# A change to a kernel

A Trainium2 kernel in raw Bass. Each change is traced through the code before it is run; then its result is given, and at the end why.

## The inputs

From the reference program:

~~~python
D_MODEL = 1024
BATCH = 1
SEQ = 512
DEPTH = 2
DEC_BATCH = 1
DEC_SEQ = 64
PAST_LEN = 256
CHUNK = 64
Q_BLOCK = 128
N_EVEN = (DEPTH + 1) // 2
N_ODD = DEPTH // 2
DEEP_ALPHA = (2.0 * DEPTH) ** 0.25
DEEP_BETA = (8.0 * DEPTH) ** -0.25
EPS = 1e-6
D_FF = 2816
GDN_H = 4
GDN_DK = 128
GDN_DV = 128
GDN_CONV = 4
GDN_QKV = GDN_H * (2 * GDN_DK + GDN_DV)
MLA_H = 4
MLA_NOPE = 128
MLA_ROPE = 64
MLA_V = 128
MLA_Q_LORA = 256
MLA_KV_LORA = 128
MLA_SCALE = (MLA_NOPE + MLA_ROPE) ** -0.5
ROPE_THETA = 10000.0
OFF_Z = GDN_QKV
OFF_B = OFF_Z + GDN_H * GDN_DV
OFF_A = OFF_B + GDN_H
OFF_QA = OFF_A + GDN_H
OFF_KVA = OFF_QA + MLA_Q_LORA
IN_COLS = OFF_KVA + MLA_KV_LORA + MLA_ROPE
MIX_OUT = GDN_H * GDN_DV + MLA_H * MLA_V
S5_M = 16
S5_G = D_MODEL // S5_M
S5_P = 64
kernel_name = 'hybrid_streaming_gdn_mla_s5'
~~~

The reference program's inputs, by name, type and shape:

~~~text
x_prompt: float32 [1, 512, 1024]
x_sample: float32 [1, 64, 1024]
c_prompt: float32 [1, 1024]
c_sample: float32 [1, 1024]
cache_mla_latent: float32 [1, 1, 256, 128]
cache_mla_krope: float32 [1, 1, 256, 64]
state_gdn: float32 [1, 1, 4, 128, 128]
state_gdn_conv: float32 [1, 1, 3, 1536]
state_s5_re: float32 [1, 1, 64, 64]
state_s5_im: float32 [1, 1, 64, 64]
w_ada: float32 [2, 1024, 9216]
b_ada: float32 [2, 9216]
ln_g: float32 [2, 3, 1024]
ln_b: float32 [2, 3, 1024]
w_ff_in: float32 [2, 2, 1024, 5632]
w_ff_out: float32 [2, 2, 2816, 1024]
w_mix_in: float32 [1, 1024, 2504]
gdn_conv_w: float32 [1, 4, 1536]
gdn_a_log: float32 [1, 4]
gdn_dt_bias: float32 [1, 4]
gdn_norm_w: float32 [1, 128]
mla_q_norm: float32 [1, 256]
mla_w_q_b: float32 [1, 256, 768]
mla_kv_norm: float32 [1, 128]
mla_w_kv_b: float32 [1, 128, 1024]
w_mix_out: float32 [1, 1024, 1024]
s5_lambda_re: float32 [1, 64, 64]
s5_lambda_im: float32 [1, 64, 64]
s5_log_dt: float32 [1, 64]
s5_b_re: float32 [1, 64, 64, 16]
s5_b_im: float32 [1, 64, 64, 16]
s5_c_re: float32 [1, 64, 16, 64]
s5_c_im: float32 [1, 64, 16, 64]
s5_d: float32 [1, 1024]
s5_w_glu: float32 [1, 1024, 1024]
s5_w_out: float32 [1, 1024, 1024]
~~~

## The kernel

This version passes the check below. Parts that the changes do not touch are left out, as marked.

~~~python
from contextlib import ExitStack
import numpy as np
import concourse.bass as bass
from concourse import mybir
F32 = mybir.dt.float32
F32R = mybir.dt.float32r
ALU = mybir.AluOpType
ACT = mybir.ActivationFunctionType
AX = mybir.AxisListType
P = 128
D = 1024
KD = D // P
SEQ, DEC = 512, 64
TOKENS = SEQ + DEC
HALF = TOKENS // 2
# ... lines 16 to 37 left out
QT = 12
# ... lines 39 to 42 left out
C_EPS = 0
C_CONV = 1
C_NORMW = C_CONV + QT * CONV
# ... lines 46 to 52 left out
C_HPI = C_OEPS + 1
C_LNS = C_HPI + 1
C_LNB = C_LNS + 1
NCOLS = C_LNB + 1
# ... lines 57 to 60 left out
OUTS = {"y": (P, KD, TOKENS), "conv_p": (P, QT, 3), "conv_s": (P, QT, 3), "gdn_p": (P, HEADS, P),
# ... lines 62 to 67 left out
def halves(ap):
    return ap.rearrange("p (a t) -> p a t", a=2)
class Chain:
    def __init__(self, eng, sem):
        self.eng, self.sem, self.n = eng, sem, 0
    def step(self, ins):
        self.n += 1
        ins.then_inc(self.sem, 1)
        self.eng.wait_ge(self.sem, self.n)
def trunk(nc, i, o):
# ... lines 78 to 106 left out
    ident = re("ident", [P, P])
# ... lines 108 to 116 left out
    cols = re("cols", [P, NCOLS])
# ... lines 118 to 145 left out
    def pair(n, width=HALF):
        return ps[:, 2 * n:2 * n + 2, 0:width]
# ... lines 148 to 230 left out
        for n_, (w, mv) in enumerate(((wh, mh), (wh, ml), (wl, mh))):
# ... lines 232 to 236 left out
        for n_, (w, mv) in enumerate(((wh, mh), (wh, ml), (wl, mh))):
# ... lines 238 to 247 left out
    def product(pe, name, b, tiles, kk, mov_hi, mov_lo, ready=None, lead=0):
# ... lines 249 to 256 left out
        for m_ in range(tiles):
            bank = pair(2 * (b % 2) + m_)
            first_k = (lead + 1 - m_) // 2
            if lead % 2 and m_ == 0:
                for a in range(2):
                    three_half(pe, bank[:, a, :], wh[:, 0, m_, :], wl[:, 0, m_, :],
                               halves(hi(0))[:, a, :], halves(lo(0))[:, a, :], True, False)
            for k in range(first_k, kk):
                if ready is not None and m_ == 0:
                    ready(k)
                mm = three(pe, bank, wh[:, k, m_, :], wl[:, k, m_, :], halves(hi(k)), halves(lo(k)),
# ... lines 268 to 270 left out
    def half_step(pe, g, b, tiles, kk, hi, lo, a, k):
        wh, wl = weights(g, tiles, kk)
        for m_ in range(tiles):
            mm = three_half(pe, pair(2 * (b % 2) + m_)[:, a, :], wh[:, k, m_, :], wl[:, k, m_, :],
                            halves(hi(k))[:, a, :], halves(lo(k))[:, a, :], k == 0, k == kk - 1)
# ... lines 276 to 299 left out
    def tail(pe, name, n, kk, mov_hi, mov_lo):
# ... lines 301 to 311 left out
        for b in range(2):
            for k in range(kk):
                step = b * kk + k
                if step == 2:
                    late_mean(pe, n, 0)
                for t in squares.get(step, ()):
                    square_sum(pe, n, 0, t)
                if step == 14:
# ... lines 320 to 346 left out
    def ffn_scalar(act, f):
        for s, (j0, n) in enumerate(SEGS):
            g0 = first[f"in{f}{s}"]
            for b in range(n):
                split_hi(act, g0 + b + 2)
                act.wait_ge(s_blk, g0 + b + 1)
                act.activation(halves(sg[:, b % 2, :]), pair(2 * (b % 2)), ACT.Silu).then_inc(s_sg, 1)
# ... lines 354 to 360 left out
    def ffn_vector(dve, f):
        site = (0, 2, 3, 5)[f]
        stages = s5_parameter_stages_vector(dve) if f == 2 else {}
        for s, (j0, n) in enumerate(SEGS):
            g0, h0 = first[f"in{f}{s}"], FT * f + j0
            for b in range(n):
                split_lo(dve, g0 + b + 2)
                dve.wait_ge(s_sg, h0 + b + 1)
                dve.tensor_tensor(halves(hf[:, b % 2, :]), pair(2 * (b % 2) + 1), halves(sg[:, b % 2, :]),
# ... lines 370 to 390 left out
    def residual_part(dve, site, b, lo, hi, st):
        a = lo // HALF
        return dve.scalar_tensor_tensor(out=x[:, b, lo:hi], in0=pair(2 * (b % 2))[:, a, lo - a * HALF:hi - a * HALF],
# ... lines 394 to 413 left out
    def mean_of_sum(pe, n, a):
        pe.wait_ge(s_ts, SUM_STEPS * n + (SUM_STEPS if a == 0 else SUM_STEPS - 1))
        pe.matmul(pair(1)[:, a, :], mean_w[:, :], tile_sum(n)[:, a * HALF:a * HALF + HALF], start=True, stop=False)
    def mean_tile(pe, k, a):
        return pe.matmul(pair(1)[:, a, :], mean_w[:, :], half(x, k, a), start=False, stop=k == KD - 1)
# ... lines 419 to 436 left out
    def quad_sums(a):
        return pair(3)[:, a, 0:QW]
    def spread_rstd(a):
        return pair(3, 512)[:, a, P:P + HALF]
    def rstd_spread(pe, n, a):
        rstd = ln_tiles(n)[2]
        pe.wait_ge(s_ri, 2 * n + a + 1)
        for j in range(QUADS):
            m = pe.matmul(spread_rstd(a)[:, QW * j:QW * j + QW], ident[:, 32 * j:32 * j + 1].broadcast_to([P, P]),
# ... lines 446 to 449 left out
    def ln_scalar(act, name, n):
        g_next = done(name)
        sq, ln_std, _ = ln_tiles(n)
        for a in range(2):
            if a == 0 or n != 3:
                split_hi(act, g_next + a)
            if a == 0:
                act.activation(sqrt_table[:, :], cols[:, C_EPS:C_EPS + 1], ACT.Sqrt)
# ... lines 458 to 463 left out
            act.activation(ln_std[:, a, 0:QW], quad_sums(a), ACT.Sqrt,
                           bias=cols[:, C_EPS:C_EPS + 1]).then_inc(s_std, 1)
# ... lines 466 to 471 left out
            for k in range(KD):
                act.wait_ge(s_nrm, ln_count(n, a, k))
                act.activation(half(x, k, a), half(x, k, a), ACT.Identity, scale=ln_g[:, n, k:k + 1],
                               bias=ln_b[:, n, k:k + 1]).then_inc(s_x, 1)
# ... lines 476 to 482 left out
    def s5_u_scalar(act, a, g_next):
        def u_part(a, k):
            lo, hi = (0, HALF) if a == 0 else (HALF, SEQ)
            act.wait_ge(s_nrm, ln_count(3, a, k))
            act.activation(uf[:, k, lo:hi], x[:, k, lo:hi], ACT.Identity, scale=u_scale[:, 4, k, 0:1],
                           bias=u_shift[:, 4, k, 0:1]).then_inc(s_uf, 1)
# ... lines 489 to 502 left out
    def u_scalar(act, n, a):
        act.wait_ge(s_sv, n + 1)
        lo, hi = (0, HALF) if a == 0 else (HALF, SEQ)
        for k in range(KD):
            if n:
                act.wait_ge(s_nrm, ln_count(n - 1, a, k))
            act.activation(u_full(n)[:, k, lo:hi], x[:, k, lo:hi], ACT.Identity, scale=u_scale[:, n, k, 0:1],
                           bias=u_shift[:, n, k, 0:1]).then_inc(s_uf, 1)
# ... lines 511 to 544 left out
    def ln_vector(dve, name, n):
# ... lines 546 to 553 left out
        for a in range(2):
            dve.wait_ge(s_mean, 2 * n + a + 1)
            for k in range(KD):
                dve.tensor_tensor(half(x, k, a), half(x, k, a), pair(1)[:, a, :], ALU.subtract).then_inc(s_cen, 1)
# ... lines 558 to 583 left out
    def ada_product(dve, w, t, st, n):
        flat = mod[:, :, :, :].rearrange("p c k b -> p (c k) b")
        ts = slice(t, t + 1) if isinstance(t, int) else bass.ds(t, 1)
# ... lines 587 to 612 left out
    def ada_load(pool, u0, u1, part):
        def body(v, fresh=False):
            for r in range(2):
# ... lines 616 to 618 left out
                ts = slice(t, t + 2) if isinstance(v, int) else bass.ds(t, 2)
                pool.dma_start(ada_w[:, r, :, :], i["w_ada"][:, ts, :]).then_inc(s_ada_w[r], 16)
        if part == 0:
# ... lines 622 to 642 left out
    def with_bias(dve, c, src):
        bias = b_ada[:, c, :].rearrange("p (k b) -> p k b", b=1).broadcast_to([P, KD, 2])
        return dve.tensor_tensor(mod[:, c, :, :], src, bias, ALU.add)
# ... lines 646 to 660 left out
    def gate_vector(dve, n):
        dve.wait_ge(s_ada_t, 2 * KD * (3 * n + 1))
        chains["dve"].step(with_bias(dve, 3 * n + 2, mod[:, 3 * n + 2, :, :]))
        w = 1.0 if n % 3 == 1 else 0.5
        chains["dve"].step(dve.tensor_scalar(res_gate[:, n, :, :], mod[:, 3 * n + 2, :, :], 1.0, w / ALPHA,
                                             ALU.add, ALU.mult))
    def scale_vector(dve, n):
        link = chains["dve"].step
# ... lines 669 to 678 left out
        g = ln_g[:, n - 1, :].rearrange("p (k b) -> p k b", b=1).broadcast_to([P, KD, 2])
        b = ln_b[:, n - 1, :].rearrange("p (k b) -> p k b", b=1).broadcast_to([P, KD, 2])
# ... lines 681 to 685 left out
    xp = ra("xp", [P, QT, PADW])
# ... lines 687 to 694 left out
    rm, rn = (rows_b(n, [P, TOKENS]) for n in ("rm", "rn"))
# ... lines 696 to 698 left out
    rr = Region(A0 + 20480, A0 + QT * PADW * 4)
    rows, t1, gcum = (rr(n, [P, TOKENS]) for n in ("rows", "t1", "gcum"))
    rt2 = Region(E1, TOP)
    qkv = rt2("qkv", [P, QT, TOKENS])
# ... lines 703 to 705 left out
    sqm = nc.alloc_sbuf_tensor_at("sqm", [P, 2, TOKENS], F32, offset=E1 + QT * TOKENS * 4)
# ... lines 707 to 718 left out
    places = (E1 + QT * TOKENS * 4, E1 + QT * TOKENS * 4 + BYTES, RM0, RM0 + BYTES, KV0, A0 + 20480, A0 + 20480 + BYTES)
# ... lines 720 to 730 left out
    ostd, oinv = (ru3(n, [P, TOKENS]) for n in ("ostd", "oinv"))
    rm2 = Region(A0, A0 + QT * PADW * 4)
# ... lines 733 to 744 left out
    ra3 = Region(A0 + QT * PADW * 4, W0)
# ... lines 746 to 751 left out
    s_conv = sem("conv_step")
# ... lines 753 to 762 left out
    s_gv = sem("gate_vector_step")
# ... lines 764 to 809 left out
    def late_pair(ti):
        return pair(ti % 2)
# ... lines 812 to 816 left out
    def mix_in_tensor(pe):
# ... lines 818 to 821 left out
        for ti in range(LATE_TILES):
# ... lines 823 to 830 left out
            for k in range(KD):
                mm = three(pe, late_pair(ti), wh[:, k, m_, :], wl[:, k, m_, :], halves(hi(k)), halves(lo(k)),
# ... lines 833 to 845 left out
    def mix_in_scalar(act):
# ... lines 847 to 850 left out
        def conv_silu(t):
            act.wait_ge(s_conv, 4 * t + 4)
# ... lines 853 to 855 left out
        for b in range(LATE):
# ... lines 857 to 860 left out
            for m_ in range(2):
                last = evacuate(pair(2 * (b % 2) + m_), 2 * b + m_)
# ... lines 863 to 866 left out
        for ti in range(LATE_TILES):
# ... lines 868 to 873 left out
            else:
                act.activation(halves(MIX_TILES[ti - 4]), late_pair(ti), ACT.Copy).then_inc(s_lt, 1)
# ... lines 876 to 886 left out
            if ti == 6:
                gates_first(act)
            if ti == 7:
                gates_softplus(act)
            if ti == 8:
                for n_ in range(8, 11):
                    norm_square(act, n_)
            if ti == 9:
                norm_std(act, 1)
            if ti == 10:
                gates_second(act)
    def mix_in_vector(dve):
        wait_u(dve, 1)
        dve.memset(xp[:, :, 0:3], 0.0).then_inc(s_pad, 1)
        dve.wait_ge(s_pad, 1)
        dve.wait_ge(s_mc, 16)
        W = PADW - 3
        def conv(t):
            if t >= 2:
                dve.wait_ge(s_qkv, t - 1)
            for a in range(CONV):
                wcol = cols[:, C_CONV + 4 * t + a:C_CONV + 4 * t + a + 1]
                if a:
                    dve.wait_ge(s_conv, 4 * t + a)
                    ins = dve.scalar_tensor_tensor(out=ctmp[:, t % 2, 0:W], in0=xp[:, t, a:a + W],
                                                   scalar=wcol, in1=ctmp[:, t % 2, 0:W],
                                                   op0=ALU.mult, op1=ALU.add)
                else:
                    ins = dve.tensor_scalar(ctmp[:, t % 2, 0:W], xp[:, t, 0:W], wcol, None, ALU.mult)
                ins.then_inc(s_conv, 1)
        for b in range(LATE):
            split_lo(dve, g_in + b + 2)
            dve.wait_ge(s_evac, g_in + b + 1)
            for m_ in range(2):
                conv(2 * b + m_)
        for b in range(LATE, 6):
            split_lo(dve, g_in + b + 2)
            for m_ in range(2):
                ti = 2 * (b - LATE) + m_
                dve.wait_ge(s_lt, ti + 1)
                conv(2 * b + m_)
        split_lo(dve, g_in + 8)
        norm_start(dve)
        norm_inverse(dve, 0)
        split_lo(dve, g_in + 9)
        for j in range(4):
            norm_apply(dve, j)
        split_lo(dve, g_in + 10)
        for j in range(4, 6):
            norm_apply(dve, j)
        gates_decay(dve)
        norm_apply(dve, 6)
        norm_inverse(dve, 1)
        split_lo(dve, g_in + 11)
        gates_last(dve)
        for j in range(7, 10):
            norm_apply(dve, j)
        norms_vector(dve)
    def norm_source(n_):
        return qkv[:, n_, :] if n_ < 8 else kvraw[:, :] if n_ == 10 else qa[:, n_ - 8, :]
    def norm_buffer(n_):
        return sqn[:, n_ % 2, :] if n_ < 8 or n_ == 10 else sqm[:, n_ - 8, :]
    def norm_square(act, n_):
        if n_ < 8:
            act.wait_ge(s_qkv, n_ + 1)
        else:
            act.wait_ge(s_lt, 8)
            act.wait_ge(s_qkv, QT)
        if 2 <= n_ < 8:
            act.wait_ge(s_nss, n_ - 1)
        if n_ == 10:
            act.wait_ge(s_nss, 8)
        act.activation(norm_buffer(n_), norm_source(n_), ACT.Square).then_inc(s_nsq, 1)
    def norm_sum(pe, n_):
        pe.wait_ge(s_nsq, n_ + 1)
        j = n_ if n_ < 8 else (0, 0, 1)[n_ - 8]
        for a in range(2):
            m = pe.matmul(pair(2)[0:16, a, :], onecol[:, 15 - j:31 - j], halves(norm_buffer(n_))[:, a, :],
                          start=n_ in (0, 8), stop=n_ in (7, 10))
        m.then_inc(s_nss, 1)
# ... lines 967 to 981 stand in the diff
    def norm_spread(pe, j):
        pe.wait_ge(s_rn, 1 if j < 8 else 2)
        if j >= 2:
# ... lines 985 to 994 stand in the diff
        spread = pair(SPREAD_PAIR[j])
        if j < 8:
            ins = dve.tensor_tensor(halves(qkv[:, j, :]), halves(qkv[:, j, :]), spread, ALU.mult)
        elif j == 8:
            for m_ in range(2):
                ins = dve.scalar_tensor_tensor(out=halves(qa[:, m_, :]), in0=halves(qa[:, m_, :]),
                                               scalar=cols[:, C_QN + m_:C_QN + m_ + 1], in1=spread,
                                               op0=ALU.mult, op1=ALU.mult)
        else:
            ins = dve.scalar_tensor_tensor(out=halves(ckv[:, 0:TOKENS]), in0=halves(kvraw[:, :]),
                                           scalar=cols[:, C_KVN:C_KVN + 1], in1=spread,
                                           op0=ALU.mult, op1=ALU.mult)
        ins.then_inc(s_ru, 1)
    def gates_first(act):
        step = lambda ins, n_: (ins.then_inc(s_ga, 1), act.wait_ge(s_ga, n_))
        act.wait_ge(s_gv, 1)
        step(act.activation(rows[0:4, :], misc[64:68, :], ACT.Sigmoid), 1)
        step(act.activation(t1[0:4, :], misc[96:100, :], ACT.Identity, bias=cols[96:100, C_DT:C_DT + 1]), 2)
        step(act.activation(t2[0:4, :], t1[0:4, :], ACT.Abs), 3)
    def gates_softplus(act):
        step = lambda ins, n_: (ins.then_inc(s_ga, 1), act.wait_ge(s_ga, n_))
        step(act.activation(t2[0:4, :], t2[0:4, :], ACT.Exp, scale=-1.0), 4)
        step(act.activation(t2[0:4, :], t2[0:4, :], ACT.Ln, bias=1.0), 5)
        step(act.activation(cols[0:4, C_ALOG:C_ALOG + 1], cols[0:4, C_ALOG:C_ALOG + 1], ACT.Exp), 6)
    def gates_second(act):
        step = lambda ins, n_: (ins.then_inc(s_ga, 1), act.wait_ge(s_ga, n_))
        act.wait_ge(s_gv, 5)
        step(act.activation(rows[32:36, :], gcum[0:4, :], ACT.Copy), 7)
        step(act.activation(t3[0:4, :], gcum[0:4, :], ACT.Exp), 8)
        step(act.activation(rows[96:100, :], t1[0:4, :], ACT.Exp), 9)
# ... lines 1025 to 1033 stand in the diff
        dve.scalar_tensor_tensor(out=t1[0:4, :], in0=t1[0:4, :], scalar=0.0, in1=t2[0:4, :], op0=ALU.max,
                                 op1=ALU.add).then_inc(s_gv, 1)
        dve.wait_ge(s_gv, 3)
        chains["dve"].step(dve.tensor_scalar(t1[0:4, :], t1[0:4, :], cols[0:4, C_ALOG:C_ALOG + 1], -1.0, ALU.mult,
                                             ALU.mult))
        dve.tensor_tensor_scan(gcum[0:4, :], rm[0:4, :], t1[0:4, :], 0.0, ALU.mult, ALU.add).then_inc(s_gv, 1)
        dve.wait_ge(s_gv, 4)
        g3 = gcum[0:4, :].rearrange("p (c t) -> p c t", t=CH)
        dve.tensor_tensor(t1[0:4, :].rearrange("p (c t) -> p c t", t=CH),
                          g3[:, :, CH - 1:CH].broadcast_to([4, 9, CH]), g3, ALU.subtract).then_inc(s_gv, 1)
    def gates_last(dve):
        dve.wait_ge(s_ga, 9)
        dve.tensor_tensor(rows[64:68, :], rows[0:4, :], t3[0:4, :], ALU.mult).then_inc(s_gv, 1)
    def norms_vector(dve):
        dve.wait_ge(s_ct, 1)
        dve.tensor_copy(ctok[:, 0:4, :], ps[:, 0, :].rearrange("p (b c) -> p b c", b=4))
        dve.tensor_copy(ctok[0:64, 4, :], ps[0:64, 1, 0:P]).then_inc(s_col, 1)
        dve.wait_ge(s_ru, 10)
        dve.wait_ge(s_col, 1)
    def norms_tensor(pe):
        pe.wait_ge(s_gv, 6)
        pe.wait_ge(s_ru, 10)
        pe.wait_ge(s_lt, LATE_TILES)
        for b, t0, n_ in BLK:
            m = pe.transpose(ps[0:n_, b // 4, (b % 4) * P:(b % 4) * P + P], rows[:, t0:t0 + n_], ident[:, :])
        m.then_inc(s_ct, 1)
    def bank(n_, rows_=P, width=P):
        return ps[0:rows_, n_, 0:HEADS * P].rearrange("p (h c) -> p h c", h=HEADS)[:, :, 0:width]
    PAIRS_OF_BLOCKS = [BLK[0:2], BLK[2:4], BLK[4:5]]
    LEVELS = 6
    def level_banks(w):
        return (5, 6, 7) if w == 0 else (0, 1, 2)
    def scan_beside(j, lv):
        return 4 * (j - 1) + lv - 1 if j and lv <= 4 else None
    def block_of_chunk_done(eng, c):
        b = c // 2
        eng.wait_ge(s_bd[b % 2], b // 2 + 1)
    def gdn_tensor(pe):
        def gram(b, t0, n_):
            w, j = b % 2, b // 2
            if w:
                pe.wait_ge(s_de[0], 3 * j + 2)
                pe.wait_ge(s_cm[0], LEVELS * j + 1)
            elif j:
                pe.wait_ge(s_bd[0], j)
# ... lines 1079 to 1086 stand in the diff
            m.then_inc(s_g1[w], 1)
            if w:
                pe.wait_ge(s_xz[0], LEVELS * j + 1)
            for h in range(HEADS):
                m = pe.matmul(bank(2, n_, n_)[:, h, :], k(h), q(h), start=True, stop=True)
            m.then_inc(s_g1[w], 1)
            if w:
                pe.wait_ge(s_kv[0], j + 1)
            for i_, f in ((3, k), (4, v)):
                for h in range(HEADS):
                    m = pe.transpose(bank(i_, n_)[:, h, :], f(h), ident[:, :])
                m.then_inc(s_g1[w], 1)
            keep_warm(pe, 7, 6)
        def first_product(b, n_, lv):
            w, j = b % 2, b // 2
            zi, cm = sets[w][4], sets[w][6]
            pe.wait_ge(s_cm[w], LEVELS * j + lv + 1)
            if lv:
                pe.wait_ge(s_xz[w], LEVELS * j + lv)
            elif w:
                pe.wait_ge(s_de[w], 3 * j + 2)
            for h in range(HEADS):
                m = pe.matmul(bank(level_banks(w)[0], n_, n_)[:, h, :], cm[0:n_, h, 0:n_],
                              zi[0:n_, h, 0:n_] if lv else ident[0:n_, 0:n_], start=True, stop=True)
            m.then_inc(s_y[w], 1)
        def updates(b, n_, lv):
            w, j = b % 2, b // 2
            xi, ys = sets[w][3], sets[w][5]
            pe.wait_ge(s_ys[w], (LEVELS - 1) * j + lv)
            for h in range(HEADS):
                m = pe.matmul(bank(level_banks(w)[1], n_, n_)[:, h, :], xi[0:n_, h, 0:n_], ys[0:n_, h, 0:n_],
                              start=True, stop=True)
            if lv < LEVELS - 1:
                for h in range(HEADS):
                    m = pe.matmul(bank(level_banks(w)[2], n_, n_)[:, h, :], ys[0:n_, h, 0:n_],
                                  xi[0:n_, h, 0:n_], start=True, stop=True)
            m.then_inc(s_zx[w], 1)
        def solution(b, n_, paired):
            w, j = b % 2, b // 2
            kp, vp, zi = sets[w][0], sets[w][1], sets[w][4]
            if j:
                pe.wait_ge(s_st, 4 * j + 1)
                pe.wait_ge(s_oc, 4 * j)
            pe.wait_ge(s_xz[w], LEVELS * (j + 1))
            pe.wait_ge(s_kv[w], j + 1)
            if w:
                pe.wait_ge(s_bd[0], j + 1)
            elif paired:
                pe.wait_ge(s_kv[1], j + 1)
            for h in range(HEADS):
                m = pe.matmul(bank(3, n_)[:, h, :], zi[0:n_, h, 0:n_], vp[0:n_, h, :], start=True, stop=True)
            for h in range(HEADS):
                m = pe.matmul(bank(4, P, n_)[:, h, :], kp[0:n_, h, :], zi[0:n_, h, 0:n_], start=True, stop=True)
            m.then_inc(s_uw[w], 1)
        pe.wait_ge(s_col, 1)
        for j, blocks in enumerate(PAIRS_OF_BLOCKS):
            for b, t0, n_ in blocks:
                gram(b, t0, n_)
                first_product(b, n_, 0)
            for lv in range(1, LEVELS):
                c = scan_beside(j, lv)
                for b, t0, n_ in blocks:
                    first_product(b, n_, lv)
                if len(blocks) == 1 and lv == LEVELS - 1:
                    keep_warm(pe, 1, 5)
                if c is not None:
                    if lv == 1:
                        pe.wait_ge(s_kv[blocks[-1][0] % 2], j + 1)
                    chunk_state(pe, c)
                for b, t0, n_ in blocks:
                    updates(b, n_, lv)
                if c is not None:
                    chunk_output(pe, c)
                if len(blocks) == 1:
                    keep_warm(pe, 1, 3 if lv < LEVELS - 1 else 5)
            for b, t0, n_ in blocks:
                solution(b, n_, len(blocks) == 2)
    def gdn_scalar(act):
        def keyed(b, n_):
            w, j = b % 2, b // 2
# ... lines 1167 to 1171 left out
            for h in range(HEADS):
                act.activation(kp[0:n_, h, :], bank(3, n_)[:, h, :], ACT.Copy, scale=col(2, h))
            for h in range(HEADS):
                act.activation(kd[0:n_, 4 * b + h, :], bank(3, n_)[:, h, :], ACT.Copy, scale=col(3, h))
            act.wait_ge(s_g1[w], 5 * j + 5)
            for h in range(HEADS):
                ins = act.activation(vp[0:n_, h, :], bank(4, n_)[:, h, :], ACT.Copy, scale=col(0, h))
            ins.then_inc(s_kv[w], 1)
        act.wait_ge(s_col, 1)
        for j_, blocks in enumerate(PAIRS_OF_BLOCKS):
            for b, t0, n_ in blocks:
# ... lines 1183 to 1189 left out
                act.activation(ys[:, :, 0:n_], bank(0, P, n_), ACT.Exp).then_inc(s_de[w], 1)
# ... lines 1191 to 1193 left out
            for lv in range(1, LEVELS):
                for b, t0, n_ in blocks:
# ... lines 1196 to 1199 left out
                    act.activation(sets[w][5][0:n_, :, 0:n_], bank(level_banks(w)[0], n_, n_),
# ... lines 1201 to 1203 left out
            for b, t0, n_ in blocks:
                w, j = b % 2, b // 2
                act.wait_ge(s_uw[w], j + 1)
                act.activation(uv[0:n_, 4 * b:4 * b + 4, :], bank(3, n_), ACT.Copy)
                act.activation(wt[:, 4 * b:4 * b + 4, 0:n_], bank(4, P, n_), ACT.Copy).then_inc(s_bd[w], 1)
    def gdn_vector(dve):
        link = chains["dve"].step
        mask = lambda m_, n_: masks[0:n_, m_:m_ + 1, 0:n_].broadcast_to([n_, HEADS, n_])
        def scaled(b, t0, n_):
# ... lines 1213 to 1218 left out
            for h in range(HEADS):
                ins = dve.tensor_scalar(dl[0:n_, h, 0:n_], bank(0, n_, n_)[:, h, :], col(1, h), 0.0, ALU.subtract,
                                        ALU.max)
            ins.then_inc(s_dx[w], 1)
            for h in range(HEADS):
                ins = dve.tensor_scalar(pt[0:n_, 4 * b + h, 0:n_], bank(0, n_, n_)[:, h, :], col(1, h), 0.0,
# ... lines 1225 to 1228 left out
            for h in range(HEADS):
                ins = dve.scalar_tensor_tensor(out=dl[0:n_, h, 0:n_], in0=bank(1, n_, n_)[:, h, :], scalar=col(0, h),
                                               in1=dl[0:n_, h, 0:n_], op0=ALU.mult, op1=ALU.mult)
            link(ins)
        def decayed(b, t0, n_):
# ... lines 1234 to 1238 left out
            dve.tensor_tensor(qg[:, :, t0:t0 + n_], qkv[:, 0:4, t0:t0 + n_], ys[:, :, 0:n_],
                              ALU.mult).then_inc(s_dx[w], 1)
        def part(b, n_, lv):
# ... lines 1242 to 1246 left out
        def start(b, n_):
# ... lines 1248 to 1250 left out
            one = ident[0:n_, 0:n_].rearrange("p (a c) -> p a c", a=1).broadcast_to([n_, HEADS, n_])
# ... lines 1252 to 1255 left out
            link(dve.tensor_tensor(pts, bank(2, n_, n_), pts, ALU.mult))
            dve.tensor_tensor(pts, pts, mask(6, n_), ALU.mult)
            dve.wait_ge(s_y[w], LEVELS * j + 1)
            dve.tensor_tensor(zi[0:n_, :, 0:n_], one, bank(level_banks(w)[0], n_, n_),
                              ALU.subtract).then_inc(s_xz[w], 1)
            dve.wait_ge(s_xz[w], LEVELS * j + 1)
        def update(b, n_, lv):
# ... lines 1263 to 1266 left out
            if lv < LEVELS - 1:
                dve.tensor_tensor(xi[0:n_, :, 0:n_], xi[0:n_, :, 0:n_], bank(xb, n_, n_), ALU.subtract)
            dve.tensor_tensor(zi[0:n_, :, 0:n_], zi[0:n_, :, 0:n_], bank(zb, n_, n_),
# ... lines 1270 to 1274 left out
        for j, blocks in enumerate(PAIRS_OF_BLOCKS):
            for b, t0, n_ in blocks:
                scaled(b, t0, n_)
                part(b, n_, 0)
                start(b, n_)
                part(b, n_, 1)
                decayed(b, t0, n_)
            for lv in range(1, LEVELS):
# ... lines 1283 to 1285 left out
                for b, t0, n_ in blocks:
                    update(b, n_, lv)
                    if lv + 1 < LEVELS:
                        part(b, n_, lv + 1)
# ... lines 1290 to 1295 left out
    def chunk_state(pe, c):
        b, r0, s = chunk(c)
        tok = slice(c * CH, c * CH + CH)
# ... lines 1299 to 1312 left out
    def chunk_output(pe, c):
        b, r0, s = chunk(c)
        pe.wait_ge(s_su, c + 1)
        for h in range(HEADS):
            m = pe.matmul(bank(3)[:, h, :], kd[r0:r0 + CH, 4 * b + h, :], uu[r0:r0 + CH, c % 2, h, :],
# ... lines 1318 to 1322 left out
        m.then_inc(s_so, 1)
    def chunk_update(dve, c):
        b, r0, s = chunk(c)
        block_of_chunk_done(dve, c)
        dve.wait_ge(s_sw, c + 1)
        if c >= 2:
            dve.wait_ge(s_so, c - 1)
        rows_ = slice(r0, r0 + CH)
        dve.tensor_tensor(uu[rows_, c % 2, :, :], uv[rows_, 4 * b:4 * b + 4, :],
                          ps[rows_, 3, :].rearrange("p (h c) -> p h c", h=HEADS), ALU.subtract).then_inc(s_su, 1)
    def chunk_next_state(dve, c):
        s = chunk(c)[2]
        dve.wait_ge(s_ku, c + 1)
        if c:
            dve.wait_ge(s_st, c + 1)
        for h in range(HEADS):
            ins = dve.scalar_tensor_tensor(out=st[:, s, h, :], in0=st[:, s, h, :], scalar=ge[:, h, c:c + 1],
                                           in1=bank(3)[:, h, :], op0=ALU.mult, op1=ALU.add)
        ins.then_inc(s_st, 1)
    def chunk_copy(act, c):
        act.wait_ge(s_so, c + 1)
        act.activation(og[:, :, c * CH:c * CH + CH],
                       ps[:, 4, 0:HEADS * CH].rearrange("p (h t) -> p h t", h=HEADS), ACT.Copy).then_inc(s_oc, 1)
    def scan_tensor(pe):
        keep_warm(pe, 1, 3)
        chunk_state(pe, 8)
        keep_warm(pe, 1, 3)
        chunk_output(pe, 8)
    def scan_vector(dve):
        chunk_update(dve, 8)
        for m_ in range(2):
            dve.wait_ge(s_ch, m_ + 1)
            dve.tensor_tensor(cq_lo[:, m_, :], qa[:, m_, :], cq_hi[:, m_, :].bitcast(F32),
                              ALU.subtract).then_inc(s_cl, 1)
        dve.wait_ge(s_s0, 16)
        chunk_next_state(dve, 8)
        dve.wait_ge(s_ch, 3)
        dve.tensor_tensor(ck_lo[:, :], ckv[:, :], ck_hi[:, :].bitcast(F32), ALU.subtract).then_inc(s_cl, 1)
        dve.wait_ge(s_st, 10)
    def st_old(c):
        return st[:, chunk(c)[2], :, :]
    def scan_scalar(act):
        act.activation(zg[:, :, :], zg[:, :, :], ACT.Silu).then_inc(s_zs, 1)
        act.wait_ge(s_su, 9)
        act.wait_ge(s_ru, 10)
        act.wait_ge(s_mk, 16)
        for m_ in range(2):
            act.activation(cq_hi[:, m_, :], qa[:, m_, :], ACT.Copy).then_inc(s_ch, 1)
        act.activation(ck_hi[:, :], ckv[:, :], ACT.Copy).then_inc(s_ch, 1)
        chunk_copy(act, 8)
    QUERY_PAIR = (0, 3, 1, 0, 3, 1)
    GATED_PAIR = (2, 0, 3, 1)
    VALUE_BANK = (4, 5, 0, 1, 6, 7, 2)
    def onorm_scalar(act):
        act.wait_ge(s_oc, 9)
        for h in range(HEADS):
            act.activation(sqo[:, h, :], og[:, h, :], ACT.Square).then_inc(s_nsq, 1)
    def onorm_std(act):
        act.wait_ge(s_nss, 15)
        act.activation(halves(ostd[0:4, :]), pair(2)[0:4], ACT.Sqrt, bias=cols[0:4, C_OEPS:C_OEPS + 1],
                       scale=1.0 / P).then_inc(s_nst, 1)
    def onorm_high(act):
        for h in range(HEADS):
            act.wait_ge(s_ru, 10 + h + 1)
            if h == 0:
                act.wait_ge(s_out, 64)
            act.activation(u_hi[:, h, :], og[:, h, :], ACT.Copy).then_inc(s_oh, 1)
    def onorm_sums(pe):
        pe.wait_ge(s_oc, 9)
        for h in range(HEADS):
            pe.wait_ge(s_nsq, 11 + h + 1)
            for a in range(2):
                m = pe.matmul(pair(2)[0:16, a, :], onecol[:, 15 - h:31 - h], halves(sqo[:, h, :])[:, a, :],
                              start=h == 0, stop=h == 3)
            m.then_inc(s_nss, 1)
    def onorm_spread(pe):
        pe.wait_ge(s_rn, 3)
        for h in range(HEADS):
            if h in (1, 2):
                pe.wait_ge(s_me, h + 3)
# ... lines 1403 to 1410 stand in the diff
        for h in range(HEADS):
# ... lines 1412 to 1417 stand in the diff
            dve.wait_ge(s_ru, 10 + h + 1)
            dve.wait_ge(s_oh, h + 1)
            dve.tensor_tensor(u_lo[:, h, :], og[:, h, :], u_hi[:, h, :].bitcast(F32), ALU.subtract).then_inc(s_ol, 1)
        for h in range(HEADS):
            dve.wait_ge(s_rb, 10 + h + 1)
            dve.wait_ge(s_zs, h + 2)
            dve.tensor_tensor(halves(og[:, h, :]), halves(og[:, h, :]), pair(GATED_PAIR[h]), ALU.mult).then_inc(s_ru, 1)
            if h:
                low(h - 1)
        low(HEADS - 1)
    s_ch = sem("latent_hi_ready")
    s_cl = sem("latent_parts_ready")
    s_mp = sem("latent_product_done")
    s_me = sem("latent_product_copied")
    s_rope = sem("rotary_tables_loaded")
    s_rp = sem("rotary_swapped")
    s_kr = sem("rotary_applied")
    s_sc = sem("scores_ready")
    s_mx = sem("row_maximum_ready")
    s_sx = sem("exponentials_ready")
    s_pn = sem("probabilities_ready")
    s_tp = sem("probabilities_turned")
    s_pc = sem("probabilities_copied")
    s_pv = sem("values_weighted")
    UNITS = [(h, qb * P, P, 0, (qb + 1) * P) for qb in range(4) for h in range(HEADS)]
    UNITS += [(h, SEQ, DEC, SEQ, DEC + PAST) for h in range(HEADS)]
    NU = len(UNITS)
    SCORE_BANK = (0, 1, 6)
    def score(n, rows_, a, b):
        return ps[0:rows_, SCORE_BANK[n % 3], a:b]
    def mla_gpsimd(pool):
        pool.wait_ge(s_out, 64)
        pool.dma_start(kr[:, TOKENS:KEYS], i["cache_rope"]).then_inc(s_rope, 16)
        pool.wait_ge(s_zs, 5)
        pool.dma_start(rope[:, :, :], i["rope"]).then_inc(s_rope, 16)
        pool.dma_start(o["latent"], ckv[:, 0:TOKENS]).then_inc(s_out, 16)
        pool.wait_ge(s_kr, 3)
        pool.dma_start(o["krope"], kr[0:64, 0:TOKENS]).then_inc(s_out, 16)
        pool.wait_ge(s_out, 96)
    def mla_tensor(pe):
        pe.wait_ge(s_cl, 2)
        pe.wait_ge(s_wlo, g_mla + 1)
        wq = [w[:, g_mla % NS, 0:1536].rearrange("p (k m c) -> p k m c", k=2, m=6) for w in (w_hi, w_lo)]
        for m_ in range(6):
            if m_ == 2:
                onorm_sums(pe)
                pe.wait_ge(s_st, 10)
            if m_ >= 3:
                pe.wait_ge(s_me, m_ - 2)
            for k in range(2):
                mm = three(pe, pair(QUERY_PAIR[m_]), wq[0][:, k, m_, :], wq[1][:, k, m_, :],
                           halves(cq_hi[:, k, :]), halves(cq_lo[:, k, :]), k == 0, k == 1)
            mm.then_inc(s_mp if m_ < 5 else s_blk, 1)
        onorm_spread(pe)
        pe.wait_ge(s_wlo, g_mla + 2)
        pe.wait_ge(s_cl, 3)
        wkv = [w[:, (g_mla + 1) % NS, 0:1024] for w in (w_hi, w_lo)]
        kh = [t.rearrange("p (a t) -> p a t", a=2) for t in (ck_hi[:, :], ck_lo[:, :])]
        for h in range(HEADS):
            pe.wait_ge(s_ru, 10 + h + 1)
            mm = three(pe, pair(GATED_PAIR[h], KPAD // 2), wkv[0][:, h * P:h * P + P], wkv[1][:, h * P:h * P + P],
                       kh[0], kh[1], True, True)
            mm.then_inc(s_mp, 1)
        for t in range(7):
            pe.wait_ge(s_me, 6 + t // 2)
            for n_, (a, b) in enumerate(((ck_hi, 0), (ck_hi, 1), (ck_lo, 0))):
                mm = pe.matmul(ps[:, VALUE_BANK[t], :], a[:, t * P:t * P + P], wkv[b][:, 512:1024], start=n_ == 0,
                               stop=n_ == 2)
            mm.then_inc(s_mp if t < 6 else s_blk, 1)
        pe.wait_ge(s_evac, g_mla + 2)
        pe.wait_ge(s_late, 32)
        for n_, (w, src) in enumerate(((swap[:, 0, :], qr[:, 0, :]), (swap[:, 0, :], qr[:, 1, :]),
                                       (swap[0:64, 1, :], misc[0:64, :]), (swap[0:64, 2, :], misc[0:64, :]))):
            for a in range(2):
                mm = pe.matmul(pair(n_)[:, a, :], w, halves(src)[:, a, :], start=True, stop=True)
            mm.then_inc(s_rp, 1)
        pe.wait_ge(s_kr, 1)
        keep_warm(pe, 0, 14)
        pe.wait_ge(s_kr, 3)
        for n in range(NU + 3):
# ... lines 1498 to 1508 left out
            if 2 <= n < NU + 2:
# ... lines 1510 to 1514 left out
                for t in range(-(-nk // P)):
                    w = min(P, nk - t * P)
                    mm = pe.transpose(ps[0:w, 2 + u % 2, t * P:t * P + nq], pp[0:nq, u % 3, t * P:t * P + w],
                                      ident[0:nq, 0:nq])
# ... lines 1519 to 1530 left out
    def mla_scalar(act):
        for m_ in range(6):
            act.wait_ge(s_mp if m_ < 5 else s_blk, m_ + 1 if m_ < 5 else g_mla + 1)
            dst = qn[:, m_, :] if m_ < 4 else qr[:, m_ - 4, :]
            act.activation(halves(dst), pair(QUERY_PAIR[m_]), ACT.Copy).then_inc(s_me if m_ < 5 else s_evac, 1)
# ... lines 1536 to 1539 left out
        for h in range(HEADS):
            act.wait_ge(s_mp, 6 + h)
            act.activation(kn[:, h, :].rearrange("p (a t) -> p a t", a=2), pair(GATED_PAIR[h], KPAD // 2),
# ... lines 1543 to 1548 left out
        for n in range(NU + 3):
            if n < NU:
# ... lines 1551 to 1554 left out
                act.activation(pp[0:nq, n % 3, 0:nk], score(n, nq, 0, nk), ACT.Exp, bias=sm[0:nq, 1, n:n + 1],
# ... lines 1556 to 1575 left out
    def mla_vector(dve):
        link = chains["dve"].step
# ... lines 1578 to 1580 left out
        for j in range(2):
            dve.wait_ge(s_rp, j + 1)
            link(dve.tensor_tensor(halves(rtmp[:, :]), pair(j), halves(rope[:, 1, :]), ALU.mult))
# ... lines 1584 to 1587 left out
        link(dve.tensor_tensor(halves(kr[:, 0:TOKENS]), pair(2), halves(rope[:, 0, :]), ALU.mult))
        link(dve.tensor_tensor(halves(rtmp[:, :]), pair(3), halves(rope[:, 1, :]), ALU.mult))
# ... lines 1590 to 1762 left out
    def power_row(a, w):
        return steps[:, a:a + w].rearrange("p (q j) -> p q j", q=1).broadcast_to([P, PAIRS, w])
# ... lines 1765 to 1790 left out
    def s5_parameter_stages_vector(dve):
        link = chains["s5"].step
        lr, li = par[:, 0, :], par[:, 1, :]
        theta = par[:, 2, :]
        dt, lrdt, th, k1, cr, ci, den, t0, radius = (sc[:, n, :] for n in range(9))
# ... lines 1796 to 1798 left out
        def one_frame():
# ... lines 1800 to 1805 left out
            turns(dve, link, th, t0)
            without_turns(dve, link, th, t0)
            link(tt(p3(ang, W), one(th).broadcast_to([P, PAIRS, W]), power_row(0, W), ALU.mult))
            link(tt(pw[:, 0, :, :], one(lrdt).broadcast_to([P, PAIRS, W]), power_row(0, W), ALU.mult))
# ... lines 1810 to 1818 left out
        def input_matrix():
# ... lines 1820 to 1824 left out
            link(dve.tensor_scalar(t0, ar, -1.0, None, ALU.add))
            link(tt(cr, t0, lr, ALU.mult))
# ... lines 1827 to 1830 left out
            link(tt(k1, t0, li, ALU.mult))
            link(tt(ci, ci, k1, ALU.subtract))
            link(tt(ci, ci, den, ALU.mult))
            crb, cib = (one(v).broadcast_to([P, PAIRS, 16]) for v in (cr, ci))
# ... lines 1835 to 1841 left out
        def last_states():
# ... lines 1843 to 1846 left out
            link(tt(t0, ai, h_re, ALU.mult))
            tt(ah[:, 0, :], ah[:, 0, :], k1, ALU.subtract)
            link(tt(ah[:, 1, :], ah[:, 1, :], t0, ALU.add))
            link(dve.tensor_scalar(c_par[:, 1, :, :], c_par[:, 1, :, :], -1.0, None, ALU.mult))
            dve.memset(hst[:, 0:LAG0], 0.0)
            link(dve.tensor_reduce(sc[:, 3, 0:16], ident[:, :].rearrange("p (g m) -> p m g", g=8), AX.X, ALU.add))
            tt(d_diag[:, :, :], sc[:, 3, 0:16].rearrange("p (k m) -> p k m", k=1).broadcast_to([P, KD, 16]),
               d_skip[:, :].rearrange("p (k m) -> p k m", m=1).broadcast_to([P, KD, 16]), ALU.mult)
        def outer(n, w, m, first_op, second_op, d, ready):
            q = slice(4 * n, 4 * n + 4)
            pr, pi = (pw[:, z, q, 0:w].rearrange("p q (j b) -> p q j b", b=1).broadcast_to([P, 4, w, 16])
                      for z in range(2))
            mr, mi = (m[:, z, q, :].rearrange("p q (b c) -> p q b c", b=1).broadcast_to([P, 4, w, 16])
# ... lines 1860 to 1877 left out
        def turning_angles():
            dve.memset(bp[:, :, :, :], 0.0).then_inc(s_pv5, 1)
            link(tt(rot[:, 1, :, :], one(theta).broadcast_to([P, PAIRS, NC]), power_row(17, NC), ALU.mult))
# ... lines 1881 to 1885 left out
        def decay():
            link(dve.tensor_copy(rho[:, :, :], one(radius).broadcast_to([P, PAIRS, NC])))
# ... lines 1888 to 1896 left out
    def s5_parameter_stages_scalar(act):
        step = lambda ins, n_: (ins.then_inc(s_pa, 1), act.wait_ge(s_pa, n_))
        def time_step():
            act.wait_ge(s_ada_t, 4 * ADA_UNITS)
            act.wait_ge(s_par, 16 * 5)
            step(act.activation(sc[:, 0, :], par[:, 2, :], ACT.Exp), 1)
        def powers():
# ... lines 1904 to 1907 left out
            step(act.activation(pw[:, 1, :, :], a3, ACT.Sin), 2)
            step(act.activation(r3, a3, ACT.Abs), 3)
            step(act.activation(r3, r3, ACT.Sin, scale=-1.0, bias=cols[:, C_HPI:C_HPI + 1]), 4)
        def input_pairs():
            act.wait_ge(s_pv5, 2)
            for z in range(2):
                for h in range(2):
                    rows_ = slice(64 * h, 64 * h + 64)
                    act.activation(bp[rows_, z, :, 16 * h:16 * h + 16], bb[rows_, z, :, :], ACT.Copy).then_inc(s_bp, 1)
        def frame():
            act.wait_ge(s_pv5, 3)
            step(act.activation(rot[:, 0, :, :], rot[:, 1, :, :], ACT.Abs), 5)
            act.activation(rot[:, 1, :, :], rot[:, 1, :, :], ACT.Sin)
            step(act.activation(rot[:, 0, :, :], rot[:, 0, :, :], ACT.Sin, scale=-1.0,
                                bias=cols[:, C_HPI:C_HPI + 1]), 6)
        return {"out20": {1: time_step, 2: powers}, "out21": {1: input_pairs, 5: frame}}
    def s5_vector(dve):
        link = chains["s5"].step
        tt = lambda out, a, b, op: dve.tensor_tensor(out, a, b, op)
        def states(n):
            r, q = n % 2, slice(4 * n, 4 * n + 4)
# ... lines 1929 to 2017 left out
    def s5_scalar(act):
# ... lines 2019 to 2056 left out
        for b in range(4):
            act.wait_ge(s_blk, g0 + b + 1)
            for m_ in range(2):
                if b >= 1:
                    act.wait_ge(s_gl, 2 * b + m_ - 1)
                ins = act.activation(halves(sg[:, m_, :]), pair(2 * (b % 2) + m_), ACT.Sigmoid)
# ... lines 2063 to 2066 left out
    def s5_tensor(pe):
        def end_matrix_turn(n):
# ... lines 2069 to 2071 left out
            for z in range(2):
                for q in range(4):
                    m = pe.transpose(ps[:, 2 + z, q * P:q * P + P], be[:, n % 2, z, q, :], ident[:, :])
            m.then_inc(s_et, 1)
        def lags(n):
            pe.wait_ge(s_wl[n % 3], 16 * (n // 3 + 1))
            for q in range(4):
# ... lines 2079 to 2081 left out
                pe.matmul(out[:, 0:16], ident[:, 32 * q:32 * q + 32], d_diag[:, n, :], start=False, stop=False)
                m = pe.matmul(out, bp[:, 1, 4 * n + q, :], powers_of[1], start=False, stop=True)
            m.then_inc(s_h5, 1)
        def frames_turn(n):
# ... lines 2086 to 2088 left out
            for j in range(SUB):
                m = pe.transpose(ps[0:NC, j // 4, (j % 4) * P:(j % 4) * P + P],
                                 uf[:, n, :].rearrange("p (c s) -> p s c", s=SUB)[:, SUB - 1 - j, :], ident[:, :])
            m.then_inc(s_t3, 1)
        def regroup(n):
            pe.wait_ge(s_u3, n + 1)
            for g in range(8):
                m = pe.transpose(ps[:, g // 4, (g % 4) * NC:(g % 4) * NC + NC], u3[0:NC, n % 2, g, :],
                                 ident[0:NC, 0:NC])
# ... lines 2098 to 2117 left out
        def state_output(u):
            r = u % 2
            pe.wait_ge(s_x5, u + 1)
            for q in range(4):
                for z in range(2):
                    for h in range(2):
                        rows_ = slice(64 * h, 64 * h + 64)
# ... lines 2125 to 2128 left out
        def output_turn(u):
# ... lines 2130 to 2132 left out
            for s in range(SUB):
                m = pe.transpose(ps[:, 6 + s // 4, (s % 4) * NC:(s % 4) * NC + NC], y3[0:NC, u % 2, s, :],
                                 ident[0:NC, 0:NC])
# ... lines 2136 to 2162 left out
    constant_loads = [(ident[:, :], i["ident"]), (mean_w[:, :], i["mean_w"]), (onecol[:, :], i["onecol"]),
                      (b_ada[:, :, :], i["b_ada"]), (ln_g[:, :, :], i["ln_g"]), (ln_b[:, :, :], i["ln_b"]),
                      (cols[:, :], i["cols"])]
    chains = {}
# ... lines 2167 to 2207 left out
    def _(act):
        chains["act"] = Chain(act, s_act)
# ... lines 2210 to 2223 left out
    def _(dve):
        chains["dve"] = Chain(dve, s_dve)
        chains["s5"] = Chain(dve, s_s5v)
# ... lines 2227 to 2254 left out
def mixer_layout(a, n, tiles):
# ... lines 2256 to 2267 left out
    a["conv_state"] = np.ascontiguousarray(n["state_gdn_conv"][0, 0].reshape(3, QT, P).transpose(2, 1, 0))
# ... lines 2269 to 2281 left out
    cols = np.zeros((P, NCOLS), np.float32)
    cols[:, C_EPS] = EPS / ALPHA ** 2
    cols[:, C_CONV:C_CONV + 48] = n["gdn_conv_w"][0].reshape(CONV, QT, P).transpose(2, 1, 0).reshape(P, 48)
    cols[:, C_NORMW] = n["gdn_norm_w"][0]
    cols[:, C_QN:C_QN + 2] = n["mla_q_norm"][0].reshape(2, P).T
    cols[:, C_KVN] = n["mla_kv_norm"][0]
    cols[96:100, C_DT] = n["gdn_dt_bias"][0]
    cols[0:4, C_ALOG] = n["gdn_a_log"][0]
    cols[0:8, C_RNS] = [128.0] * 4 + [1.0] * 4
    cols[0:8, C_RNB] = [128.0 * EPS] * 4 + [EPS] * 4
    cols[0:2, C_LNS] = [1.0 / 256, 1.0 / 128]
    cols[0:2, C_LNB] = EPS
    cols[:, C_OEPS] = EPS
    cols[:, C_HPI] = np.pi / 2
    a["cols"] = cols
def returned(r):
    y = r["y"].transpose(1, 0, 2).reshape(D, TOKENS).T
    conv = {s: r["conv_" + s].transpose(2, 1, 0).reshape(1, 1, 3, QT * P) for s in "ps"}
# ... lines 2300 to 2304 left out
def shape_constants():
# ... lines 2306 to 2330 left out
    return {"steps": steps, "ident": eye(P, dtype=float32), "mean_w": np.full((P, P), 1.0 / D, float32), "masks": masks,
# ... lines 2332 to 2367 left out
~~~

## The check

Each version is built for the chip and then run in the instruction-level simulator with its race detector on. The run must end, and the outputs must be finite and agree with the reference within bounds. A version can fail by a data race, a semaphore race, a deadlock, NaN or inf, wrong values, a read of memory that it has not written, or a refusal by the build. The simulator fills memory that was never written with NaN and refuses most reads of bytes that still belong to an earlier tile.

## Change 1, to the kernel above

~~~diff
--- before.py
+++ after.py
@@ -967,15 +967,16 @@
     def norm_std(act, part):
         if part == 0:
             act.wait_ge(s_nss, 8)
+            act.wait_ge(s_gv, 1)
             act.activation(halves(rn[0:8, :]), pair(2)[0:8], ACT.Sqrt, bias=cols[0:8, C_RNB:C_RNB + 1],
                            scale=cols[0:8, C_RNS:C_RNS + 1]).then_inc(s_nst, 1)
         else:
             act.wait_ge(s_nss, 11)
-            act.activation(halves(rn[32:34, :]), pair(2)[0:2], ACT.Sqrt, bias=cols[0:2, C_LNB:C_LNB + 1],
+            act.activation(halves(rm[32:34, :]), pair(2)[0:2], ACT.Sqrt, bias=cols[0:2, C_LNB:C_LNB + 1],
                            scale=cols[0:2, C_LNS:C_LNS + 1]).then_inc(s_nst, 1)
     def norm_inverse(dve, part):
         dve.wait_ge(s_nst, part + 1)
-        r = rn[0:8, :] if part == 0 else rn[32:34, :]
+        r = rn[0:8, :] if part == 0 else rm[32:34, :]
         dve.reciprocal(r, r).then_inc(s_rn, 1)
     SPREAD_PAIR = (2, 3, 2, 3, 2, 3, 3, 2, 3, 2)
     SPREAD_FREE = (0, 0, 1, 2, 3, 4, 6, 5, 7, 8)
@@ -985,10 +986,10 @@
             pe.wait_ge(s_ru, SPREAD_FREE[j])
         if j == 7:
             pe.wait_ge(s_nst, 2)
-        r, c = (slice(0, 8), j) if j < 8 else (slice(32, 34), 24 + j)
+        r, c = (rn, j) if j < 8 else (rm, 24 + j)
         for a in range(2):
-            m = pe.matmul(pair(SPREAD_PAIR[j])[:, a, :], ident[r, c:c + 1].broadcast_to([r.stop - r.start, P]),
-                          halves(rn[r, :])[:, a, :], start=True, stop=True)
+            m = pe.matmul(pair(SPREAD_PAIR[j])[:, a, :], ident[:, c:c + 1].broadcast_to([P, P]),
+                          halves(r[:, :])[:, a, :], start=True, stop=True)
         m.then_inc(s_rb, 1)
     def norm_apply(dve, j):
         dve.wait_ge(s_rb, j + 1)
@@ -1025,9 +1026,12 @@
     def norm_start(dve):
         dve.wait_ge(s_out, 32)
         dve.memset(ckv[:, KEYS:KPAD], 0.0)
-        dve.memset(rm[0:4, :], 1.0)
-        dve.memset(rows[:, :], 0.0).then_inc(s_gv, 1)
+        dve.wait_ge(s_conv, 4 * QT)
+        for t in (rm, rn, gcum, rows):
+            m = dve.memset(t[:, :], 0.0)
+        m.then_inc(s_gv, 1)
         dve.wait_ge(s_gv, 1)
+        chains["dve"].step(dve.memset(rm[0:4, :], 1.0))
         dve.memset(rm[0:4, :].rearrange("p (c t) -> p c t", t=CH)[:, :, 0:1], 0.0).then_inc(s_gv, 1)
     def gates_decay(dve):
         dve.wait_ge(s_ga, 6)
@@ -1079,8 +1083,8 @@
                 pe.wait_ge(s_bd[1], j)
             q, k, v = (lambda h, i_=i_: qkv[:, 4 * i_ + h, t0:t0 + n_] for i_ in range(3))
             for h in range(HEADS):
-                m = pe.matmul(bank(0, P, n_)[:, h, :], ident[0:4, h:h + 1].broadcast_to([4, P]),
-                              gcum[0:4, t0:t0 + n_], start=True, stop=True)
+                m = pe.matmul(bank(0, P, n_)[:, h, :], ident[:, h:h + 1].broadcast_to([P, P]),
+                              gcum[:, t0:t0 + n_], start=True, stop=True)
             m.then_inc(s_g1[w], 1)
             for h in range(HEADS):
                 m = pe.matmul(bank(1, n_, n_)[:, h, :], k(h), k(h), start=True, stop=True)
@@ -1403,8 +1407,8 @@
             elif h == 3:
                 pe.wait_ge(s_evac, g_mla + 1)
             for a in range(2):
-                m = pe.matmul(pair(GATED_PAIR[h])[:, a, :], ident[0:4, h:h + 1].broadcast_to([4, P]),
-                              halves(oinv[0:4, :])[:, a, :], start=True, stop=True)
+                m = pe.matmul(pair(GATED_PAIR[h])[:, a, :], ident[:, h:h + 1].broadcast_to([P, P]),
+                              halves(oinv[:, :])[:, a, :], start=True, stop=True)
             m.then_inc(s_rb, 1)
     def onorm_vector(dve):
         dve.wait_ge(s_zs, 1)
@@ -1412,6 +1416,7 @@
             dve.wait_ge(s_nsq, 11 + h + 1)
             dve.scalar_tensor_tensor(out=og[:, h, :], in0=og[:, h, :], scalar=cols[:, C_NORMW:C_NORMW + 1],
                                      in1=zg[:, h, :], op0=ALU.mult, op1=ALU.mult).then_inc(s_zs, 1)
+        chains["dve"].step(dve.memset(oinv[:, :], 0.0))
         dve.wait_ge(s_nst, 3)
         dve.reciprocal(oinv[0:4, :], ostd[0:4, :]).then_inc(s_rn, 1)
         def low(h):
~~~

### Trace

1. The diff, hunk by hunk.
- `norm_std`: part 0 gains `act.wait_ge(s_gv, 1)`. Part 1 writes `rm[32:34, :]` instead of `rn[32:34, :]`.
- `norm_inverse`: part 1 inverts `rm[32:34, :]`.
- `norm_spread`: the contraction grows from 8 or 2 partitions to 128. It reads all of `rn` (j < 8) or all of `rm` (j = 8, 9), with column `j` or `24 + j` of `ident`.
- `norm_start`: waits for `s_conv` 48, zeroes `rm, rn, gcum, rows` in full, then sets `rm[0:4]` to 1.0 through the chain.
- `gram`: contracts over 128 partitions of `gcum`.
- `onorm_spread`: contracts over 128 partitions of `oinv`.
- `onorm_vector`: adds a full memset of `oinv` before the wait on `s_nst`.

2. Selection in `norm_spread`. For j = 0, column 0 is one at row 0 and selects `rn` row 0. For j = 7 it is row 7. For j = 8, c = 32 selects `rm` row 32, and for j = 9, c = 33 selects row 33. The old slice `ident[32:34, c]` chose the same two rows. Each result is one value plus 127 zero products, so it stays exact as long as every row is finite.

3. Is every row of `rn` written before PE reads it? `for t in (rm, rn, gcum, rows): m = dve.memset(t[:, :], 0.0)` covers 128 partitions × 576 columns. Rows 0 to 7 are then overwritten by ACT and inverted by DVE. Only the last memset carries `then_inc(s_gv, 1)`. The Trainium skill states that the VectorE queue is strict FIFO, but it also warns that a same-engine read after write needs a semaphore. No DVE reader depends on FIFO alone: the next line is `dve.wait_ge(s_gv, 1)`, on the last memset of a FIFO stream. At least three instructions and that wait separate the `rn` memset from any reader. ACT's Sqrt into `rn[0:8]` is held by the new wait, and PE waits for `s_rn` 1. Rows 8 to 127 are finite zeros by then.

4. `rm` has two kinds of rows. Rows 0 to 3 become 1.0, with zeros at each chunk start, and rows 32 to 33 become the inverse deviations. PE at j = 8 reads all of them, so the write of `rm[0:4]` must be finished. The order on DVE is: `s_gv` 1, the chained memset of 1.0 (waited), the chunk-start memset (`s_gv` 2), then `gates_decay`. There `dve.wait_ge(s_gv, 3)` comes before the scan, so 2 has been counted as well. `norm_inverse(dve, 1)` comes after `gates_decay`, and PE waits for `s_rn` 2. Rows 0 to 3 hold 0 or 1 and meet zero weights.

5. Does ACT's write of `rm[32:34]` race with the full memset? `norm_std(act, 1)` runs at `ti == 9`, after `gates_first` at `ti == 6` with its `act.wait_ge(s_gv, 1)`. The scan reads `rm[0:4]` only, which is disjoint. PE reads `rn`, not `rm`, for j ≤ 7, so ACT's write no longer touches the tile that PE reads in full. Had it stayed in `rn`, the widened read for j = 6 could have overlapped it. The move closes that.

6. `s_gv` counts: `norm_start` gives 1 and 2, `gates_decay` gives 3, 4 and 5, and `gates_last` gives 6. The 1.0 memset goes to `s_dve` through `Chain`, which counts itself. The waits on 3, 4, 5 and 6 keep their meaning.

7. Bytes under `gcum`. `rr = Region(A0 + 20480, A0 + QT * PADW * 4)` overlays the tail of `xp`. `rows`, `t1` and `gcum` take 2304 bytes each, so `gcum` starts at 20480 + 4608 = 25088. With rows of about 2.3 KB, that falls in `xp` tiles 10 and 11. conv(11) reads there shortly before, so would the memset destroy its input? `dve.wait_ge(s_conv, 4 * QT)` asks for 48. Twelve `conv` calls give four increments each, tap 3 of tile 11 being number 48. All reads are over. The state DMAs out of `xp` are covered by `dve.wait_ge(s_out, 32)`, and ACT's evacuations of `xp` precede conv by `s_evac` and `s_lt`.

8. Can the `s_conv` wait hang? All 48 increments belong to instructions earlier in the same DVE stream, so it adds no foreign dependence.

9. Can ACT's new `s_gv` wait hang? `s_gv` 1 needs `split_lo(dve, g_in + 8)`, `s_out` 32 and conv(11), which needs `s_qkv` 10 and `s_lt` 4. If ACT issued `norm_std(act, 0)` before the high split of group `g_in + 8` or before the silu of tile 9, there would be a cycle. Those call sites are in the lines left out around 868 to 886. The printed lines show that `gates_first` at `ti == 6` already needs the same `s_gv` 1, so every ACT prerequisite of `norm_start` is met by `ti == 6`. Whether part 0 sits much earlier is not shown, and no printed line yields a cycle.

10. Bytes under `rn`. It was first written by ACT after `s_nss` 8 and is now zeroed earlier, in `norm_start`. `places` names `RM0` and `RM0 + BYTES` for later use. Those later writers follow `s_col`, which follows `s_ru` 10, and `s_ru` 10 follows every spread. The previous tenant of those bytes is in lines left out.

11. `gram`. `ident[:, h]` selects row h of `gcum` for h = 0 to 3. Rows 4 to 127 are zero from `norm_start`, and rows 0 to 3 come from the scan, seen through `pe.wait_ge(s_gv, 6)` and `s_col`. The visible `places` list uses `A0 + 20480` and `A0 + 20480 + BYTES`, whose buffers lie over `rows` and `t1`, and stops before `gcum`. The first block (t0 = 0, 128 columns) and the last (64 columns) read inside 576 columns. Each output of 128 columns stays in bank 0.

12. `oinv`. The memset is stepped, then `s_nst` 3 is awaited, then `oinv[0:4]` is written and `s_rn` reaches 3. PE waits for `s_rn` 3 before reading 128 rows, so there is neither NaN nor overlap. The memset now comes before `s_nss` 15 is known, while PE may still read `sqo`. By then `s_nsq` 15 has been awaited, so ACT has passed `s_oc` 9 and the scan outputs are done. `ostd` and `oinv` come from one region; where `sqo` lies is not printed.

13. Legality: a step-0 stationary operand `ident[:, c:c+1].broadcast_to([P, P])` is already used in `rstd_spread`. Moving width is 288 or at most 128 columns, within one bank. The memsets start at partition 0 in SBUF on VectorE.

14. Weighing. Each widened contraction has a full zero fill before it, and the count of each wait matches. The riskiest new access is the zeroing of `gcum` over `xp` tiles 10 and 11, closed by `dve.wait_ge(s_conv, 4 * QT)`. What remains is the unseen position of `norm_std(act, 0)` and the unseen earlier tenants of `rn` and `oinv`. The forecast is a pass.

Verdict before the run: it passes the check (chance of passing: 83 in 100).

### Result

The version passed the check. It also gave the right result on a Trainium2 chip.

## Why change 1 passed

A near version failed with a data race:

~~~text
RaceCondition: Single-core race (core 0)
WRITE(gcum_101) without proper synchronization with prior op READ(xp_89) which is DVE instruction #416, but this WRITE is only synchronized with DVE instructions through #415.
[cut]
~~~

From that version to this one:

~~~diff
--- before.py
+++ after.py
@@ -1027,4 +1027,5 @@
         dve.wait_ge(s_out, 32)
         dve.memset(ckv[:, KEYS:KPAD], 0.0)
+        dve.wait_ge(s_conv, 4 * QT)
         for t in (rm, rn, gcum, rows):
             m = dve.memset(t[:, :], 0.0)
~~~

The easiest place to break is the new full memset of `gcum`. `gcum` is the third 2304-byte tile of `Region(A0 + 20480, A0 + QT * PADW * 4)`, so it begins at A0 + 25088, over the tail of `xp`. `conv` reads `xp` there. Before each tap `a` above 0, its only wait on `s_conv` is for `4 * t + a`, and tap 0 has none; after tile 11 the DVE has therefore waited for 47 of 48 increments, and the last tap is unwaited.

The added `dve.wait_ge(s_conv, 4 * QT)` asks for 48, the completion of that tap. Without it, the message reports `WRITE(gcum_101)` against `READ(xp_89)`, DVE instruction #416, with synchronization only through #415. The tap is not named; #416 is likely tap 3 of tile 11.

The deciding rule comes from the message: a DVE write over bytes read by an earlier DVE instruction needs a wait or an explicit drain that covers that read, and queue order does not count. The skill page warns only of read-after-write; no chip run of the near version is shown.

Before the change, `norm_start` did not write `gcum`, whose first printed write was the later scan. The widened matmuls hold because `rn`, `rm`, `gcum` and `oinv` are zeroed in full first, and `rm[32:34]` keeps ACT's second Sqrt out of `rn` during the full reads.

The trace in hindsight. The forecast was right, and step 7 decided it: it found `gcum` at 25088 over `xp`, counted 12 × 4 = 48 and named the closing wait, the same line the near version lacks. Step 7 places the bytes in tiles 10 and 11 without a printed `PADW`. Step 9 rested on the left-out call site of `norm_std(act, 0)`, steps 10 and 12 on unseen earlier tenants of `rn` and `oinv`, and step 11 on an unprinted `BYTES`. The pass settles these doubts for the checker, and the chip gave the right result too.

To carry over. When a clear is widened or added over a tile that overlays an earlier buffer, find the last same-engine read of those bytes and check that a wait or an explicit drain covers that read, not only the one before it.
